# A change to a kernel

A Trainium2 kernel in Tile for eight cores. Each change is traced through the code before it is run; then its result is given, and at the end why.

## The inputs

From the reference program:

~~~python
D_MODEL = 2048
BATCH = 1
SEQ = 256
DEPTH = 2
GRID_W = 64
CTX_LEN = 256
HEAD_DIM = 128
A_Q_HEADS = 8
A_KV_HEADS = 2
B_Q_HEADS = 8
B_KV_HEADS = 2
WINDOW = 128
ATTN_BLOCK = 128
ROPE_THETA = 10000.0
AXIS_DIM = HEAD_DIM // 2
Q_WIDTH = (A_Q_HEADS + B_Q_HEADS) * HEAD_DIM
KV_WIDTH = (A_KV_HEADS + B_KV_HEADS) * HEAD_DIM
ATTN_IN_WIDTH = Q_WIDTH + 2 * KV_WIDTH
HYENA_ORDER = 2
HYENA_IN_WIDTH = (HYENA_ORDER + 1) * D_MODEL
SHORT_CONV = 3
FILTER_EMB = 33
FILTER_HIDDEN = 64
DECAY_TARGET = 1e-2
FAST_DECAY_PCT = 0.3
SLOW_DECAY_PCT = 1.5
MAX_DECAY = math.log(DECAY_TARGET) / FAST_DECAY_PCT
MIN_DECAY = math.log(DECAY_TARGET) / SLOW_DECAY_PCT
D_FF = 4 * D_MODEL
N_MOD = 6
N_ATTN_LAYERS = (DEPTH + 1) // 2
N_HYENA_LAYERS = DEPTH // 2
EPS = 1e-6
kernel_name = 'hybrid_swa_axial_hyena_dit_block'
~~~

The reference program's inputs, by name, type and shape, before any split over the cores:

~~~text
x: bfloat16 [1, 256, 2048]
c: bfloat16 [1, 2048]
ctx: bfloat16 [1, 256, 2048]
c_ctx: bfloat16 [2048]
mod_w: bfloat16 [2, 2048, 12288]
mod_b: bfloat16 [2, 12288]
norm_mix_g: bfloat16 [2, 2048]
norm_mlp_g: bfloat16 [2, 2048]
attn_w_in: bfloat16 [1, 2048, 3072]
attn_w_out: bfloat16 [1, 2048, 2048]
attn_sink: bfloat16 [1, 8]
attn_q_norm: bfloat16 [1, 128]
attn_k_norm: bfloat16 [1, 128]
hy_w_in: bfloat16 [1, 2048, 6144]
hy_b_in: bfloat16 [1, 6144]
hy_conv_w: bfloat16 [1, 3, 6144]
hy_conv_b: bfloat16 [1, 6144]
hy_f_w1: bfloat16 [1, 33, 64]
hy_f_b1: bfloat16 [1, 64]
hy_f_freq1: bfloat16 [1, 64]
hy_f_w2: bfloat16 [1, 64, 64]
hy_f_b2: bfloat16 [1, 64]
hy_f_freq2: bfloat16 [1, 64]
hy_f_w3: bfloat16 [1, 64, 4096]
hy_skip: bfloat16 [1, 2, 2048]
hy_w_out: bfloat16 [1, 2048, 2048]
hy_b_out: bfloat16 [1, 2048]
mlp_w1: bfloat16 [2, 2048, 8192]
mlp_w2: bfloat16 [2, 8192, 2048]
final_g: bfloat16 [2048]
~~~

## The kernel

This version passes the check below. Parts that the changes do not touch are left out, as marked.

~~~python
import contextlib
import math
import ml_dtypes
import numpy as np
import concourse.bass as bass
from concourse import mybir
BF = mybir.dt.bfloat16
F32 = mybir.dt.float32
HF = mybir.dt.float16
ALU = mybir.AluOpType
ACTF = mybir.ActivationFunctionType
AX = mybir.AxisListType
ALL = ("core_a", "core_b", "hbm")
RG = [list(range(8))]
EPS = 1e-6
NEG = -1e30
def input_shard_spec():
    return {
        "norm_mix_g": (None, ALL),
        "norm_mlp_g": (None, ALL),
        "attn_w_out": (None, None, ALL),
        "attn_sink": (None, ("core_b", "hbm")),
# ... lines 23 to 29 left out
def _bf(a):
    return np.ascontiguousarray(np.asarray(a, np.float32)).astype(ml_dtypes.bfloat16)
def _hf(a):
    return np.ascontiguousarray(np.asarray(a, np.float32)).astype(np.float16)
# ... lines 34 to 75 left out
def kernel(tc, ins, outs):
    nc = tc.nc
    V, S, G, PE = nc.vector, nc.scalar, nc.gpsimd, nc.tensor
# ... lines 79 to 81 left out
    with contextlib.ExitStack() as es:
# ... lines 83 to 86 left out
        NW = 23
        DEPTH = 3
# ... lines 89 to 92 left out
        ORDER = mybir.DependencyInfo(mybir.DependencyClass.NoSync, mybir.DependencyReason.DATA)
        SYNC = mybir.DependencyInfo(mybir.DependencyClass.Sync, mybir.DependencyReason.DATA)
        def wtile(shape, dt=BF):
            wn[0] += 1
            return wp.tile(list(shape), dt, name=f"w{wn[0]}", tag="w", bufs=NW)
        def wload(dst, src):
            d = nc.sync.dma_start(out=dst, in_=src)
            if len(wdma) >= DEPTH:
                tc.add_manual_dep(d.ins, wdma[-DEPTH].ins.name, SYNC, reason="weight stream depth")
            while gates:
                tc.add_manual_dep(d.ins, gates.pop().ins.name, SYNC, reason="exchange before weights")
            wdma.append(d)
            for _ in range(2):
                if late:
                    o, i = late.pop(0)
                    e = nc.sync.dma_start(out=o, in_=i)
                    tc.add_manual_dep(e.ins, d.ins.name, ORDER, reason="tables between the weights")
            return d
        def wchunk(src3, a, b):
            t = wtile([128, a, b])
            wload(t[:], src3)
            return t
        def psum(tag, shape):
            return ps.tile(list(shape), F32, name=tag, tag=tag, bufs={"acc": 4, "mm": 2, "sm": 2}[tag])
        warm_src = cp.tile([128, 256], BF, name="warm_src")
        nc.vector.memset(warm_src[:], 0.0)
        def warm(n):
            pt = psum("mm", (128, 256))
            for _ in range(n):
                PE.matmul(pt[:], warm_src[:, 0:128], warm_src[:], start=True, stop=True)
        _n = [0]
        def tmp(shape, dt, tag, bufs=2):
            _n[0] += 1
            return wk.tile(list(shape), dt, name=f"{tag}_{_n[0]}", tag=tag, bufs=bufs)
        def mod_w_chunks(l, j):
            src = ins["mod_w"][l, :, bass.ds(pid * 256 + j * 2048, 256)].rearrange("(p k) c -> p k c", k=16)
            return [wchunk(src[:, h * 8 : h * 8 + 8, :], 8, 256) for h in range(2)]
        def half_chunks(ap):
            v = ap.rearrange("(r h p) c -> h p r c", h=2, p=128)
            return [wchunk(v[h], 8, 256) for h in range(2)]
        def w1_chunks(l, hs=(0, 1), qs=range(4)):
            v = ins["mlp_w1"][l].rearrange("(r h p) c -> h p r c", h=2, p=128)
            return [[wchunk(v[h, :, 2 * i : 2 * i + 2, :], 2, 1024) for i in qs] for h in hs]
        def w2_chunks(l, ks=range(8)):
            v = ins["mlp_w2"][l].rearrange("(k p) c -> k p c", p=128)
            return [wchunk(v[i].unsqueeze(1), 1, 2048) for i in ks]
        ident = cp.tile([128, 128], BF, name="ident")
        crow = cp.tile([128, 2, 16], BF, name="crow")
        S.dma_start(out=crow[:, 0, :], in_=ins["c"][0, :].rearrange("(p k) -> p k", k=16))
        S.dma_start(out=crow[:, 1, :], in_=ins["c_ctx"][:].rearrange("(p k) -> p k", k=16))
        prow = cp.tile([64, 256], BF, name="prow")
        V.memset(prow[:], 0.0)
        def six(ap, n):
            return ap.rearrange("(j c) -> j c", j=n)
        S.dma_start(out=prow[0:6, :], in_=six(ins["mod_b"][0, :], 6)[:, bass.ds(pid * 256, 256)])
        S.dma_start(out=prow[6:12, :], in_=six(ins["mod_b"][1, :], 6)[:, bass.ds(pid * 256, 256)])
        S.dma_start(out=prow[12:14, :], in_=ins["norm_mix_g"][:, :])
        S.dma_start(out=prow[14:16, :], in_=ins["norm_mlp_g"][:, :])
        S.dma_start(out=ident[:], in_=tb["identb"][:, :])
        wm, xin = {}, {}
        def x_load(s, nm, ts=(0, 1)):
            for t in ts:
                xin[s, t] = wtile([128, 2048])
                wload(xin[s, t][:], ins[nm][0, t * 128 : t * 128 + 128, :])
# ... lines 157 to 160 left out
        per = cp.tile([128, 258], BF, name="per")
        ld(out=per[:], in_=tb["per"][bass.ds(pid, 1), :, :].rearrange("o p c -> (o p) c"))
        rope = cp.tile([128, 2, 2, 128], HF, name="rope")
        ld(out=rope[:], in_=tb["rope"][:, :, :, :])
        gqk = cp.tile([128, 2, 128], BF, name="gqk")
# ... lines 166 to 168 left out
        onesf = cp.tile([128, 128], F32, name="onesf")
        V.memset(onesf[:], 1.0)
        onesb = cp.tile([128, 1], BF, name="onesb")
        V.memset(onesb[:], 1.0)
        mhalf = cp.tile([128, 4], F32, name="mhalf")
        V.memset(mhalf[:], -0.5)
        def rsqrt(out, ss, scale):
            n = out.shape[-1]
            a = tmp([128, 4], F32, "rsq_a")
            V.tensor_scalar(a[:, 0:n], ss, scale, EPS, op0=ALU.mult, op1=ALU.add)
            return G.tensor_tensor(out, a[:, 0:n], mhalf[:, 0:n], op=ALU.pow)
        prmT = cp.tile([128, 2, 64], F32, name="prmT")
        def param_cols(lo, hi):
            pp = psum("sm", (128, 2, 64))
            for h in range(2):
                PE.matmul(pp[:, h, 0:hi], prow[0:hi, h * 128 : h * 128 + 128], ident[0:hi, 0:hi], start=True, stop=True)
            V.tensor_copy(prmT[:, :, lo:hi], pp[:, :, lo:hi])
        mods = {}
        def do_mod(l, j, n=1, tag="sm"):
            mod_add(l, j, mod_mm(l, j, n, tag), n)
        def mod_mm(l, j, n=1, tag="sm"):
            ch = wm.pop((l, j))
            pm = psum(tag, (128, 2, 2))
# ... lines 192 to 201 left out
        def mod_add(l, j, pm, n=1):
            m = cp.tile([128, 2, 2], F32, name=f"mod{l}{j}")
            bias = prmT[:, :, l * 6 + j : l * 6 + j + 1]
            if n == 2:
                bias = bias.to_broadcast([128, 2, 2])
            V.tensor_tensor(m[:, :, 0:n], pm[:, :, 0:n], bias, op=ALU.add)
            mods[l, j] = m
        def exchange(dst, src, pattern, kind, stream):
            with tc.collective(replica_groups=RG, shared_outs=[dst[:]], sems=1, stream=stream) as cc:
                (rv,) = cc.sems
                inc = cc.remote_dma_broadcast_einops(dst[:], src, remote_sem=rv, **{kind: pattern})
                cc.wait_inc(rv, inc, acquire=[dst[:]])
                return cc.last_trigger
        def gather(dst, src, stream):
            return exchange(dst, src, "R p f -> S p R f", "repeat", stream)
        def recv(i, h):
            return wk.tile([128, 8, 256], BF, name=f"recv{i}{h}", tag=f"recv{i % 2}{h}", bufs=1)
        kT = wk.tile([128, 512], HF, name="kT")
        qT = wk.tile([128, 2, 256], HF, name="qT")
        vv = wk.tile([128, 4, 128], BF, name="vv")
        xss = cp.tile([128, 2, 2, 2], F32, name="xss")
        xrs = cp.tile([128, 2, 2], F32, name="xrs")
        hT = {}
        xns = {}
        junk = wtile([128, 2048])
        def square(s, t):
            S.activation(junk[:, 0:1024], xin[s, t][:, 0:1024], ACTF.Square, accum_out=xss[:, s, 0, t : t + 1])
            V.scalar_tensor_tensor(
                junk[:, 1024:2048],
                xin[s, t][:, 1024:2048],
                1.0,
                xin[s, t][:, 1024:2048],
                op0=ALU.mult,
                op1=ALU.mult,
                accum_out=xss[:, s, 1, t : t + 1],
            )
        def root(s, t):
            V.tensor_tensor(xss[:, s, 0, t : t + 1], xss[:, s, 0, t : t + 1], xss[:, s, 1, t : t + 1], op=ALU.add)
            rsqrt(xrs[:, s, t : t + 1], xss[:, s, 0, t : t + 1], 1.0 / 2048)
        def norm(s, t):
            d = xns[s, t] = tmp([128, 128], HF, "dx", 4)
            V.tensor_scalar(d[:], ident[:], xrs[:, s, t : t + 1], None, op0=ALU.mult)
        def turn_h(s, h, fill=()):
            hT[s, h] = wtile([128, 8, 256], HF)
            fill = list(fill)
            for r in range(8):
                c = (r * 2 + h) * 128
                pt = psum("mm" if r % 2 else "sm", (128, 256))
                for t in range(2):
                    PE.matmul(pt[:, t * 128 : t * 128 + 128], xin[s, t][:, c : c + 128], xns[s, t][:], start=True, stop=True)
                a_ap = e0r[:, r, h * 2 + s : h * 2 + s + 1]
                s_ap = e0r[:, r, 4 + h * 2 + s : 5 + h * 2 + s]
                if r % 2 == 0:
                    V.tensor_scalar(hT[s, h][:, r, :], pt[:], a_ap, s_ap, op0=ALU.mult, op1=ALU.add)
                else:
                    S.activation(hT[s, h][:, r, :], pt[:], ACTF.Identity, scale=a_ap, bias=s_ap)
                for f in fill[2 * r : 2 * r + 2]:
                    f()
        def kv_mm(out, s, t, h):
            def one(r):
                PE.matmul(
                    out,
                    hT[s, h][:, r, t * 128 : t * 128 + 128],
                    wkv[h][:, r, :, :].rearrange("p a b -> p (a b)"),
                    start=(h == 0 and r == 0),
                    stop=(h == 1 and r == 7),
                )
            return [lambda r=r: one(r) for r in range(8)]
        def run(fs):
            for f in fs:
                f()
        def sqsum(out, in_):
            j = tmp([128, 128], BF, "sqj", 1)
            S.activation(j[:], in_, ACTF.Square, accum_out=out)
        last_root = []
        def rblend(out, ss):
            last_root[:] = [rsqrt(out, ss, 1.0 / 128)]
            V.tensor_scalar(out, out, ff[:, 0:1], ff[:, 1:2], op0=ALU.mult, op1=ALU.add)
        ET = mybir.EngineType
        with tc.manual_schedule(engines={ET.DVE, ET.Pool, ET.PE, ET.Activation}):
            cact = cp.tile([128, 16, 2], HF, name="cact")
            ce = cp.tile([128, 2, 16], F32, name="ce")
# ... lines 284 to 296 left out
            e0 = cp.tile([128, 2, 2, 2], F32, name="e0")
# ... lines 298 to 301 left out
            e0r = cp.tile([128, 8, 8], F32, name="e0r")
# ... lines 303 to 310 left out
                    wload(t[:, :, q, :], src.rearrange("(r h p) c -> h p r c", h=2, p=128)[h])
                wkv.append(t)
            wq = half_chunks(wi[:, bass.ds(pid * 256, 256)])
            ff = cp.tile([128, 2], F32, name="ff")
            G.tensor_copy(ff[:], per[:, 256:258])
            geff = cp.tile([128, 3, 2, 2, 32], HF, name="geff")
            gf = geff[:].rearrange("p q a b c -> p q (a b c)")
            G.tensor_scalar(gf[:, 1:3], gqk[:], ff[:, 0:1], ff[:, 1:2], op0=ALU.mult, op1=ALU.add)
            G.tensor_scalar(gf[:, 1, :], gf[:, 1, :], 128.0**-0.5, 0.0, op0=ALU.mult, op1=ALU.add)
            G.tensor_copy(gf[:, 0, :], gf[:, 1, :])
            rt = cp.tile([128, 2, 2, 3, 2, 2, 32], HF, name="rt")
            ropev = rope[:].rearrange("p t s (a b c) -> p t s a b c", a=2, b=2)
            for t in range(2):
                G.tensor_tensor(
                    rt[:, t, 0].rearrange("p q a b c -> p q (a b c)"),
                    gf,
                    rope[:, t, 0, :].unsqueeze(1).to_broadcast([128, 3, 128]),
                    op=ALU.mult,
                )
                for b in range(2):
                    G.tensor_tensor(
                        rt[:, t, 1, :, :, b],
                        geff[:, :, :, 1 - b],
                        ropev[:, t, 1, :, b].unsqueeze(1).to_broadcast([128, 3, 2, 32]),
                        op=ALU.mult,
                    )
            nsink = cp.tile([128, 2], F32, name="nsink")
            nf = cp.tile([128, 1], F32, name="nf")
            nf1 = cp.tile([128, 1], F32, name="nf1")
            G.tensor_scalar(nf[:], ff[:, 0:1], -NEG, 0.0, op0=ALU.mult, op1=ALU.add)
            G.tensor_scalar(nf1[:], ff[:, 1:2], -1.0, 0.0, op0=ALU.mult, op1=ALU.add)
            square(0, 0)
            turn_h(1, 0)
            root(0, 0)
            turn_h(1, 1)
            square(0, 1)
            root(0, 1)
            norm(0, 0)
            norm(0, 1)
            ckv = [psum("acc", (128, 256)) for _ in range(2)]
            xkv = [psum("acc", (128, 2, 2, 2, 32)) for _ in range(2)]
            def xkv_mm(t, h):
                return kv_mm(xkv[t][:].rearrange("p h a b c -> p (h a b c)"), 0, t, h)
            turn_h(0, 0, kv_mm(ckv[0][:], 1, 0, 0) + kv_mm(ckv[1][:], 1, 1, 0))
            turn_h(0, 1, xkv_mm(0, 0) + xkv_mm(1, 0))
            run(kv_mm(ckv[0][:], 1, 0, 1) + kv_mm(ckv[1][:], 1, 1, 1))
            run(xkv_mm(0, 1) + xkv_mm(1, 1))
            snk = cp.tile([128, 2], BF, name="snk")
            late.append((snk[:], ins["attn_sink"][0:1, :].to_broadcast([128, 2])))
            xown = wk.tile([128, 2, 256], BF, name="xown", tag="xsq", bufs=2)
# ... lines 361 to 370 left out
            fgb = cp.tile([128, 256], BF, name="fgb")
            late.append((fgb[:], ins["final_g"][:].unsqueeze(0).to_broadcast([128, 256])))
            noffs = cp.tile([128, 2], F32, name="noffs")
# ... lines 374 to 378 left out
            fprow = cp.tile([4, 64], BF, name="fprow")
            for k, nm in enumerate(("hy_f_b1", "hy_f_freq1", "hy_f_b2", "hy_f_freq2")):
                late.append((fprow[k : k + 1, :], ins[nm][0:1, :]))
            fw1 = cp.tile([33, 64], BF, name="fw1")
            late.append((fw1[:], ins["hy_f_w1"][0]))
            fw2 = cp.tile([64, 64], BF, name="fw2")
            late.append((fw2[:], ins["hy_f_w2"][0]))
            identf = cp.tile([128, 128], F32, name="identf")
# ... lines 387 to 389 left out
            fw = cp.tile([128, 2, 384], HF, name="fw")
            late.append((fw[:], tb["fw"][:, :, :]))
            iv = cp.tile([96, 4, 256], HF, name="iv")
# ... lines 393 to 396 left out
            w1 = w1_chunks(0, (0,))
            nrq, rqs = {}, {}
            rtq = rt[:].rearrange("p t s q a b c -> p t s q (a b c)")
            kns = {}
            for t in range(2):
                pt = ckv[t]
                kss = tmp([128, 1], F32, "kss")
                sqsum(kss[:], pt[:, 0:128])
                S.activation(vv[:, 2 + t, :], pt[:, 128:256], ACTF.Copy)
                kns[t] = tmp([128, 1], F32, "rk")
                rblend(kns[t][:], kss[:])
            for t in range(2):
                kn = tmp([128, 128], HF, "kn")
                V.scalar_tensor_tensor(
                    kn[:], ckv[t][:, 0:128], kns[t][:, 0:1], gf[:, 2, :], op0=ALU.mult, op1=ALU.mult
                )
                p2 = psum("sm", (128, 128))
                PE.matmul(p2[:], kn[:], ident[:], start=True, stop=True)
                S.activation(kT[:, 256 + t * 128 : 384 + t * 128], p2[:], ACTF.Copy)
            def x_post(t):
                pt = xkv[t]
                pf = pt[:].rearrange("p h a b c -> p h (a b c)")
                kss = tmp([128, 1], F32, "kss")
                sqsum(kss[:], pf[:, 0, :])
                S.activation(vv[:, t, :], pf[:, 1, :], ACTF.Copy)
                rk = tmp([128, 1], F32, "rk")
                rsqrt(rk[:], kss[:], 1.0 / 128)
                ka = tmp([128, 128], HF, "ka")
                kb = tmp([128, 2, 2, 32], HF, "kb")
                V.tensor_tensor(ka[:], pf[:, 0, :], rtq[:, t, 0, 2], op=ALU.mult)
                for b in range(2):
                    V.tensor_tensor(kb[:, :, b], pt[:, 0, :, 1 - b], rt[:, t, 1, 2, :, b], op=ALU.mult)
                V.tensor_tensor(ka[:], ka[:], kb[:].rearrange("p a b c -> p (a b c)"), op=ALU.add)
                V.tensor_scalar(rk[:], rk[:], ff[:, 0:1], ff[:, 1:2], op0=ALU.mult, op1=ALU.add)
                dk = tmp([128, 128], HF, "kn")
                V.tensor_scalar(dk[:], ident[:], rk[:, 0:1], None, op0=ALU.mult)
                p2 = psum("sm", (128, 128))
                PE.matmul(p2[:], ka[:], dk[:], start=True, stop=True)
                S.activation(kT[:, t * 128 : t * 128 + 128], p2[:], ACTF.Copy)
            pqs = {}
            def q_mm(t):
                pt = pqs[t] = psum("acc", (128, 2, 128))
                for h in range(2):
                    for r in range(8):
                        PE.matmul(
                            pt[:].rearrange("p h d -> p (h d)"),
                            hT[0, h][:, r, t * 128 : t * 128 + 128],
                            wq[h][:, r, :],
                            start=(h == 0 and r == 0),
                            stop=(h == 1 and r == 7),
                        )
            q_mm(0)
            x_post(0)
            q_mm(1)
            x_post(1)
            G.tensor_scalar(nsink[:], snk[:], nf1[:, 0:1], nf[:, 0:1], op0=ALU.mult, op1=ALU.add)
        def q_rope(t):
            pt = pqs[t]
            qk = tmp([128, 2, 2, 2, 32], HF, "qk")
            qkf = qk[:].rearrange("p h a b c -> p h (a b c)")
            S.activation(qkf, pt[:], ACTF.Copy)
            ssq = tmp([128, 2], F32, "ssq")
            for h in (0, 1):
                sqsum(ssq[:, h : h + 1], pt[:, h, :])
            ra = tmp([128, 2, 128], HF, "ra")
            rb = tmp([128, 2, 2, 2, 32], HF, "rb")
            V.tensor_tensor(ra[:], qkf, rtq[:, t, 0, 0:2], op=ALU.mult)
            for b in range(2):
                V.tensor_tensor(rb[:, :, :, b], qk[:, :, :, 1 - b], rt[:, t, 1, 0:2, :, b], op=ALU.mult)
            V.tensor_tensor(ra[:], ra[:], rb[:].rearrange("p h a b c -> p h (a b c)"), op=ALU.add)
            p2 = psum("sm", (128, 2, 128))
            for h in range(2):
                PE.matmul(p2[:, h, :], ra[:, h, :], ident[:], start=True, stop=True)
            rqs[t] = tmp([128, 2], F32, "rq")
            nrq[t] = tmp([128, 2], F32, "nrq")
            a = tmp([128, 4], F32, "rsq_a")
            V.tensor_scalar(a[:, 0:2], ssq[:], 1.0 / 128, EPS, op0=ALU.mult, op1=ALU.add)
            G.tensor_tensor(rqs[t][:], a[:, 0:2], mhalf[:, 0:2], op=ALU.pow)
            return p2
        def q_put(t, p2):
            V.tensor_copy(qT[:, :, t * 128 : t * 128 + 128], p2[:])
            V.tensor_scalar(rqs[t][:], rqs[t][:], ff[:, 0:1], ff[:, 1:2], op0=ALU.mult, op1=ALU.add)
            V.tensor_scalar(nrq[t][:], rqs[t][:], -1.0, None, op0=ALU.mult)
        orecv, pts, prs, sts, pTs = [], {}, {}, {}, {}
        def score(h, t):
            pt = pts[h, t] = psum("acc", (128, 512))
            PE.matmul(pt[:], qT[:, h, t * 128 : t * 128 + 128], kT[:], start=True, stop=False)
            o = (1 - t) * 128
            PE.matmul(pt[:, o : o + 128], ident[:], per[:, t * 128 : t * 128 + 128], start=False, stop=True)
        def soft(h, t):
            st = sts[h, t] = tmp([128, 8], F32, "st", 4)
            V.tensor_reduce(st[:, 0:1], pts[h, t][:], axis=AX.X, op=ALU.max)
            V.tensor_scalar(
                st[:, 1:2], st[:, 0:1], nrq[t][:, h : h + 1], nsink[:, h : h + 1], op0=ALU.mult, op1=ALU.min
            )
            pr = prs[h, t] = tmp([128, 512], BF, "pr", 4)
            S.activation(
                pr[:], pts[h, t][:], ACTF.Exp, bias=st[:, 1:2], scale=rqs[t][:, h : h + 1], accum_out=st[:, 2:3]
            )
            S.activation(st[:, 4:5], nsink[:, h : h + 1], ACTF.Exp, scale=-1.0, bias=st[:, 1:2])
        dgs = {}
        def den(h, t):
            st = sts[h, t]
            V.tensor_tensor(st[:, 5:6], st[:, 2:3], st[:, 4:5], op=ALU.add)
            V.reciprocal(st[:, 6:7], st[:, 5:6])
            dg = dgs[h, t] = tmp([128, 128], BF, "dg", 4)
            G.tensor_scalar(dg[:], ident[:], st[:, 6:7], 0.0, op0=ALU.mult, op1=ALU.add)
        def turn(h, t):
            pr, dg = prs[h, t], dgs[h, t]
            if t == 0:
                pTs[h] = tmp([128, 4, 256], BF, "pT")
            p2 = psum("sm", (128, 4, 128))
            for kt in range(4):
                PE.matmul(p2[:, kt, :], pr[:, kt * 128 : kt * 128 + 128], dg[:], start=True, stop=True)
            return p2
        def put(h, t, p2):
            S.activation(pTs[h][:, 0:2, t * 128 : t * 128 + 128], p2[:, 0:2], ACTF.Copy)
            V.tensor_copy(pTs[h][:, 2:4, t * 128 : t * 128 + 128], p2[:, 2:4])
        def weigh(h):
            po = psum("mm", (128, 256))
# ... lines 517 to 521 left out
            else:
                S.activation(osend[:], po[:], ACTF.Copy)
            rv = recv(1, h)
            trig = gather(rv, osend[:], f"e1{h}")
            orecv.append(rv)
            return trig
        fw1f = cp.tile([33, 64], F32, name="fw1f")
        cast = G.tensor_copy(fw1f[:], fw1[:])
        tc.add_manual_dep(cast.ins, last_root[0].ins.name, ORDER, reason="after the norms")
        fw2f = cp.tile([64, 64], F32, name="fw2f")
        cast = G.tensor_copy(fw2f[:], fw2[:])
        tc.add_manual_dep(cast.ins, last_root[0].ins.name, ORDER, reason="after the norms")
        with tc.manual_schedule(engines={ET.DVE, ET.PE}):
            p2 = q_rope(0)
            q_put(0, p2)
            score(0, 0)
            score(1, 0)
            p2 = q_rope(1)
            soft(0, 0)
            q_put(1, p2)
            score(0, 1)
            score(1, 1)
            soft(1, 0)
# ... lines 545 to 562 left out
        xT = cp.tile([128, 2, 256], F32, name="xT")
# ... lines 564 to 571 left out
        fpT = cp.tile([64, 4], F32, name="fpT")
# ... lines 573 to 575 left out
        MAGIC = 12582912.0
        def sin_layer(out, pt, c):
            u = tmp([64, 256], F32, "f_su", 1)
            V.tensor_scalar(u[:], pt, fpT[:, c : c + 1], fpT[:, c + 1 : c + 2], op0=ALU.add, op1=ALU.mult)
            n = tmp([64, 256], F32, "f_sn", 1)
            V.tensor_scalar(n[:], u[:], 1.0 / (2 * math.pi), MAGIC, op0=ALU.mult, op1=ALU.add)
            V.tensor_scalar(n[:], n[:], -MAGIC, None, op0=ALU.add)
            V.scalar_tensor_tensor(u[:], n[:], -2 * math.pi, u[:], op0=ALU.mult, op1=ALU.add)
            V.tensor_scalar(u[:], u[:], math.pi, -math.pi, op0=ALU.min, op1=ALU.max)
            S.activation(out, u[:], ACTF.Sin)
# ... lines 586 to 590 left out
        def filt_sin1():
            p1 = psum("sm", (64, 256))
            PE.matmul(p1[:], fw1f[:], feats[:], start=True, stop=True)
            sin_layer(hid1[:], p1[:], 0)
        def filt_sin2():
            p1 = psum("sm", (64, 256))
            PE.matmul(p1[:], fw2f[:], hid1[:], start=True, stop=True)
            sin_layer(hid2[:], p1[:], 2)
        hf = tmp([128, 2, 2, 256], BF, "P")
        hsq = tmp([128, 2, 2, 256], BF, "P")
        def filt_time():
            for t in range(2):
                p1 = psum("sm", (128, 2, 256))
                PE.matmul(
                    p1[:].rearrange("p o c -> p (o c)"),
                    hid2[:, t * 128 : t * 128 + 128],
                    fw3[:].rearrange("p o c -> p (o c)"),
                    start=True,
                    stop=True,
                )
                V.tensor_tensor(hf[:, t], p1[:], decay[:, t, :].unsqueeze(1).to_broadcast([128, 2, 256]), op=ALU.mult)
                G.tensor_tensor(hsq[:, t], hf[:, t], hf[:, t], op=ALU.mult)
        hn = cp.tile([128, 4], F32, name="hn")
        hrn = cp.tile([128, 4], F32, name="hrn")
        dsk = cp.tile([128, 4, 128], BF, name="dsk")
        def filt_norm():
            pn = psum("sm", (128, 4))
            for o in range(2):
                for h in range(2):
                    for t in range(2):
                        PE.matmul(
                            pn[:, o * 2 + h : o * 2 + h + 1],
                            hsq[:, t, o, h * 128 : h * 128 + 128],
                            onesb[:],
                            start=(t == 0),
                            stop=(t == 1),
                        )
            rsqrt(hn[:], pn[:], 1.0)
            V.reciprocal(hrn[:], hn[:])
            for o in range(2):
                for h in range(2):
                    k = o * 2 + h
                    V.tensor_tensor(hrn[:, k : k + 1], hrn[:, k : k + 1], prmT[:, h, 31 + o : 32 + o], op=ALU.mult)
                    V.tensor_scalar(dsk[:, k, :], ident[:], hrn[:, k : k + 1], None, op0=ALU.mult)
        Hf = cp.tile([96, 2, 4, 256], BF, name="Hf")
        Hn = cp.tile([96, 2, 2, 256], BF, name="Hn")
        def filt_dft(o, g2):
            p1 = psum("sm", (96, 2, 256))
            for g in range(2):
                gg = g2 * 2 + g
                for t in range(2):
                    PE.matmul(
                        p1[:, g, :], fw[:, t, gg * 96 : gg * 96 + 96], hf[:, t, o, :], start=(t == 0), stop=(t == 1)
                    )
            V.tensor_copy(Hf[:, o, 2 * g2 : 2 * g2 + 2, :], p1[:])
            if g2:
                S.activation(Hn[:, o], p1[:], ACTF.Copy, scale=-1.0)
        filt_sin1()
        def Acol(l, gcol, j):
            a = cp.tile([128, 2, 1], F32, name=f"A{l}{j}")
            V.tensor_scalar(a[:], mods[l, j][:, :, 0:1], 1.0, None, op0=ALU.add)
            V.tensor_tensor(a[:], a[:], prmT[:, :, gcol : gcol + 1], op=ALU.mult)
            return a
        def send_shift(l, j):
            snd = cp.tile([128, 2], BF, name=f"shs{l}{j}")
            V.tensor_copy(snd[:], mods[l, j][:, :, 0])
            rv = cp.tile([128, 8, 2], BF, name=f"shr{l}{j}")
            gather(rv, snd[:], f"sh{l}{j}")
            return rv
        class XSend:
            def __init__(self, i, A, g):
                self.i, self.g = i, g
                self.rv = [None, None]
                self.sq = tmp([128, 2, 256], BF, "xsq")
                self.gA = tmp([128, 2, 1], F32, "gA")
                self.xA = tmp([128, 2, 256], F32, "xA", 1)
                V.tensor_tensor(self.gA[:], A[:], g[:, :, 0:1], op=ALU.mult)
                for h in range(2):
                    S.activation(self.xA[:, h, :], xT[:, h, :], ACTF.Copy, scale=A[:, h, 0:1])
            def half(self, h, pt):
                snd = tmp([128, 256], BF, "xsnd")
                V.scalar_tensor_tensor(snd[:], pt, self.gA[:, h, 0:1], self.xA[:, h, :], op0=ALU.mult, op1=ALU.add)
                V.scalar_tensor_tensor(xT[:, h, :], pt, self.g[:, h, 0:1], xT[:, h, :], op0=ALU.mult, op1=ALU.add)
                S.activation(self.sq[:, h, :], xT[:, h, :], ACTF.Square)
                self.rv[h] = recv(self.i, h)
                self.trig = gather(self.rv[h], snd[:], f"e{self.i}{h}")
            def norms(self):
                pss = psum("sm", (128, 2))
                for t in range(2):
                    for h in range(2):
                        PE.matmul(
                            pss[:, t : t + 1],
                            self.sq[:, h, t * 128 : t * 128 + 128],
                            onesb[:],
                            start=(h == 0),
                            stop=(h == 1),
                        )
                sn = tmp([128, 2], F32, "ssn")
                V.tensor_copy(sn[:], pss[:])
                self.sr = tmp([128, 8, 2], F32, "ssr")
                gates.append(gather(self.sr, sn[:], f"s{self.i}"))
# ... lines 692 to 704 left out
        def out_proj(w, rv, xs, mid=None):
            pts = [psum("mm", (128, 256)) for _ in range(2)]
            for hs in range(2):
                for h in range(2):
                    for r in range(8):
                        PE.matmul(
                            pts[h][:],
                            w[hs][:, r, h * 128 : h * 128 + 128],
                            rv[hs][:, r, :],
                            start=(hs == 0 and r == 0),
                            stop=(hs == 1 and r == 7),
                        )
                if hs == 0 and mid:
                    mid()
            for h in range(2):
                xs.half(h, pts[h][:])
            gates.append(xs.trig)
        def bc2(rsb):
            return rsb[:].unsqueeze(1).to_broadcast([128, 2, 256])
        def proj(accs, w_of, n_tiles, rv, hs):
            for n in range(n_tiles):
                for r in range(8):
                    PE.matmul(
                        accs[n // 2][:, n % 2, :],
                        w_of(hs, r, n),
                        rv[hs][:, r, :],
                        start=(n % 2 == 0 and hs == 0 and r == 0),
                        stop=(hs == 1 and r == 7),
                    )
        def mlp_bias(w1, shr, l):
            b1 = cp.tile([128, 8], F32, name=f"b1{l}")
            pb = psum("mm", (128, 8))
            def tile_of(n):
                for hs in range(2):
                    for r in range(8):
                        PE.matmul(
                            pb[:, n : n + 1],
                            w1[hs][r // 2][:, r % 2, n * 128 : n * 128 + 128],
                            shr[:, r, hs : hs + 1],
                            start=(hs == 0 and r == 0),
                            stop=(hs == 1 and r == 7),
                        )
                if n == 7:
                    V.tensor_copy(b1[:], pb[:])
            return b1, tile_of
        hid_ops = []
        def mlp_up(w1, xs, b1, hooks):
            accs = [psum("acc", (128, 2, 256)) for _ in range(4)]
            hid = tmp([128, 8, 256], BF, "hid", 1)
            for hs in range(2):
                for q in range(4):
                    for n in (2 * q, 2 * q + 1):
                        for r in range(8):
                            PE.matmul(
                                accs[q][:, n % 2, :],
                                w1[hs][r // 2][:, r % 2, n * 128 : n * 128 + 128],
                                xs.rv[hs][:, r, :],
                                start=(n % 2 == 0 and hs == 0 and r == 0),
                                stop=(n % 2 == 1 and hs == 1 and r == 7),
                            )
                    if hs:
                        t = tmp([128, 2, 256], F32, "hu")
                        V.tensor_tensor(t[:], accs[q][:], bc2(xs.rsb), op=ALU.mult)
                        u = tmp([128, 2, 256], BF, "mu")
                        for n in (2 * q, 2 * q + 1):
                            S.activation(u[:, n % 2], t[:, n % 2], ACTF.Relu, bias=b1[:, n : n + 1])
                        eng = V if q == 3 else G
                        hid_ops.append(eng.tensor_tensor(hid[:, 2 * q : 2 * q + 2, :], u[:], u[:], op=ALU.mult))
                    hooks.get((hs, q), lambda: None)()
                if hs == 0:
                    xs.scale()
            return hid
        def reduce(rv):
            pt = psum("sm", (128, 256))
            for r in range(8):
                PE.matmul(pt[:], ident[:], rv[:, r, :], start=(r == 0), stop=(r == 7))
            return pt
        def mlp_down(w2, hid, i, after_first, after_send=None):
            res = []
            def down(pt, h, q, ks):
                for d in (2 * q, 2 * q + 1):
                    c = (d * 2 + h) * 128
                    for k in ks:
                        PE.matmul(
                            pt[:, d % 2, :],
                            w2[k][:, 0, c : c + 128],
                            hid[:, k, :],
                            start=(d % 2 == 0 and k == 0),
                            stop=(d % 2 == 1 and k == 7),
                        )
# ... lines 795 to 819 left out
            return res
        do_mod(0, 3, 1, "acc")
        sh03 = send_shift(0, 3)
        do_mod(0, 4, 1, "acc")
        do_mod(0, 2, 1, "acc")
        xs = XSend(2, Acol(0, 14, 4), mods[0, 2])
        warm(6)
        out_proj(wo, orecv, xs, filt_sin2)
        w1[1] += w1_chunks(0, (1,), (2, 3))[0]
        b1, bias = mlp_bias(w1, sh03, 0)
        bias(0)
        bias(1)
        xs.norms()
        bias(2)
        w2 = w2_chunks(0)
        wm[0, 5] = mod_w_chunks(0, 5)
        for j in (1, 0):
# ... lines 837 to 839 left out
        for j in (2, 0, 1):
            hw[j] = half_chunks(hv[:, bass.ds(pid * 256 + j * 2048, 256)])
        hooks = {
            (0, 0): lambda: (filt_time(), bias(3)),
            (0, 1): lambda: (filt_dft(0, 0), bias(4)),
            (0, 2): lambda: (filt_norm(), bias(5)),
            (0, 3): lambda: (filt_dft(0, 1), bias(6), bias(7)),
            (1, 0): lambda: (filt_dft(1, 0), do_mod(0, 5)),
            (1, 1): lambda: (filt_dft(1, 1), do_mod(1, 1)),
            (1, 3): lambda: do_mod(1, 0),
        }
        hid = mlp_up(w1, xs, b1, hooks)
        sh10 = send_shift(1, 0)
        xs = XSend(4, Acol(1, 13, 1), mods[0, 5])
        def mod12():
            wm[1, 2] = mod_w_chunks(1, 2)
        res = mlp_down(w2, hid, 3, lambda r: xs.half(0, reduce(r)[:]), mod12)
        JS = (2, 0, 1)
        def hw_of(hs, r, n):
            return hw[JS[n // 2]][hs][:, r, (n % 2) * 128 : (n % 2) * 128 + 128]
        accs = [psum("acc", (128, 2, 256)) for _ in range(3)]
        def proj1(n):
            for r in range(8):
                PE.matmul(
                    accs[n // 2][:, n % 2, :], hw_of(0, r, n), xs.rv[0][:, r, :], start=(n % 2 == 0 and r == 0), stop=False
                )
        b6 = cp.tile([128, 6], F32, name="b6")
        pb6 = psum("mm", (128, 8))
        def bias6(ns):
            for n in ns:
                for hs in range(2):
                    for r in range(8):
                        PE.matmul(
                            pb6[:, n : n + 1],
                            hw_of(hs, r, n),
                            sh10[:, r, hs : hs + 1],
                            start=(hs == 0 and r == 0),
                            stop=(hs == 1 and r == 7),
                        )
# ... lines 879 to 894 left out
        ones16 = cp.tile([128, 128], HF, name="ones16")
        G.memset(ones16[:], 1.0)
        bd = cp.tile([128, 2, 128], HF, name="bd")
        cw = cp.tile([128, 2, 3, 3, 128], HF, name="cw")
        for j in (2, 0, 1):
            for h in range(2):
                for k in range(3):
                    i = 19 + 3 * k + j
                    d = G.tensor_scalar(cw[:, h, j, k, :], ident[:], prmT[:, h, i : i + 1], 0.0, op0=ALU.mult, op1=ALU.add)
                    tc.add_manual_dep(d.ins, hid_ops[-2].ins.name, ORDER, reason="after the first MLP")
        wsum = cp.tile([128, 2, 3], F32, name="wsum")
# ... lines 906 to 908 left out
        def u_bias(q):
            j = JS[q]
            b = tmp([128, 2], F32, "mb", 3)
            V.tensor_tensor(b[:], b6[:, 2 * q : 2 * q + 2], prmT[:, :, 16 + j], op=ALU.add)
            t = uts[q] = tmp([128, 2, 258], HF, "ut", 3)
            G.tensor_scalar(t[:, :, 0], b[:], -1.0, 0.0, op0=ALU.mult, op1=ALU.add)
            G.tensor_scalar(t[:, :, 257], b[:], -1.0, 0.0, op0=ALU.mult, op1=ALU.add)
            b2 = ubs[q] = tmp([128, 2], F32, "mb2", 3)
            G.tensor_tensor(b2[:], b[:], wsum[:, :, j], op=ALU.mult)
            G.tensor_tensor(b2[:], b2[:], prmT[:, :, 28 + j], op=ALU.add)
        def u_scale(q):
            V.tensor_tensor(uts[q][:, :, 1:257], accs[q][:], bc2(xs.rsb), op=ALU.mult)
        def u_conv(q, h):
            j = JS[q]
            p = psum("sm", (128, 256))
            for k in range(3):
                PE.matmul(p[:], cw[:, h, j, k, :], uts[q][:, h, k : k + 256], start=(k == 0), stop=(k == 2))
            o = wk.tile([128, 256], BF, name=f"u{j}{h}")
            S.activation(o[:], p[:], ACTF.Identity, bias=ubs[q][:, h : h + 1])
            us[j, h] = o
# ... lines 929 to 944 left out
        def proj2(q):
            for n in (2 * q, 2 * q + 1):
                for r in range(8):
                    PE.matmul(accs[q][:, n % 2, :], hw_of(1, r, n), xs.rv[1][:, r, :], start=False, stop=(r == 7 and n % 2 == 1))
        class Conv:
            def __init__(self, o, h, gate, z=None, zt=None):
                self.z, self.o, self.h, self.gate, self.zt = z, o, h, gate, zt
            def turn(self):
                p1 = psum("sm", (128, 2, 128))
                for t in range(2):
                    PE.matmul(p1[:, t, :], self.z[:, t * 128 : t * 128 + 128], ident[:], start=True, stop=True)
                self.zt = tmp([128, 2, 128], BF, "zt")
                V.tensor_copy(self.zt[:], p1[:])
            def fwd(self):
# ... lines 959 to 963 left out
                X = tmp([96, 4, 128], BF, "X")
                S.activation(X[:], p2[:], ACTF.Copy)
                hs = slice(h * 128, h * 128 + 128)
                P = self.P = tmp([96, 4, 2, 128], BF, "P")
# ... lines 968 to 1028 left out
        gb = cp.tile([128, 2, 1], F32, name="gb")
# ... lines 1030 to 1033 left out
        warm(16)
        out_proj(hwo, zr, xs)
        b1, bias = mlp_bias(w1, sh13, 1)
        bias(0)
        bias(1)
        xs.norms()
        bias(2)
        w2 += w2_chunks(1, range(2, 8))
        wm[1, 5] = mod_w_chunks(1, 5)
        hooks = {
            (0, 0): lambda: bias(3),
            (0, 1): lambda: bias(4),
            (0, 2): lambda: bias(5),
            (0, 3): lambda: (bias(6), bias(7)),
            (1, 2): lambda: do_mod(1, 5),
        }
        hid = mlp_up(w1, xs, b1, hooks)
        frv = []
        fss = cp.tile([128, 2, 2], F32, name="fss")
        dg5 = cp.tile([128, 2, 128], HF, name="dg5")
        for h in range(2):
            V.tensor_scalar(dg5[:, h, :], ident[:], mods[1, 5][:, h, 0:1], None, op0=ALU.mult)
        xnat = tmp([128, 2, 2, 128], F32, "xA", 1)
        for h in range(2):
            p1 = psum("sm", (128, 2, 128))
            for t in range(2):
                PE.matmul(p1[:, t, :], xT[:, h, t * 128 : t * 128 + 128], identf[:], start=True, stop=True)
# ... lines 1061 to 1108 left out
~~~

## The check

Each version is built for the chip and then run in the instruction-level simulator with its race detector on. The run must end, and the outputs must be finite and agree with the reference within bounds. A version can fail by a data race, a semaphore race, a deadlock, NaN or inf, wrong values, a read of memory that it has not written, or a refusal by the build. The simulator fills memory that was never written with NaN and refuses most reads of bytes that still belong to an earlier tile. Tile gives a tile its slot at its first write; tiles of one tag take their slots in the order in which the code first writes them, while other ready work may be reordered; a deadlock over slots is found when the kernel is built.

## Change 1, to the kernel above

~~~diff
--- before.py
+++ after.py
@@ -235,6 +235,11 @@
                 op1=ALU.mult,
                 accum_out=xss[:, s, 1, t : t + 1],
             )
+        def square_pool(s, t):
+            G.scalar_tensor_tensor(
+                junk[:], xin[s, t][:], 1.0, xin[s, t][:], op0=ALU.mult, op1=ALU.mult, accum_out=xss[:, s, 0, t : t + 1]
+            )
+            rsqrt(xrs[:, s, t : t + 1], xss[:, s, 0, t : t + 1], 1.0 / 2048)
         def root(s, t):
             V.tensor_tensor(xss[:, s, 0, t : t + 1], xss[:, s, 0, t : t + 1], xss[:, s, 1, t : t + 1], op=ALU.add)
             rsqrt(xrs[:, s, t : t + 1], xss[:, s, 0, t : t + 1], 1.0 / 2048)
@@ -311,6 +316,13 @@
                     wload(t[:, :, q, :], src.rearrange("(r h p) c -> h p r c", h=2, p=128)[h])
                 wkv.append(t)
             wq = half_chunks(wi[:, bass.ds(pid * 256, 256)])
+            turn_h(1, 0)
+            turn_h(1, 1)
+            square_pool(0, 0)
+            square(0, 1)
+            root(0, 1)
+            norm(0, 0)
+            norm(0, 1)
             ff = cp.tile([128, 2], F32, name="ff")
             G.tensor_copy(ff[:], per[:, 256:258])
             geff = cp.tile([128, 3, 2, 2, 32], HF, name="geff")
@@ -339,22 +351,14 @@
             nf1 = cp.tile([128, 1], F32, name="nf1")
             G.tensor_scalar(nf[:], ff[:, 0:1], -NEG, 0.0, op0=ALU.mult, op1=ALU.add)
             G.tensor_scalar(nf1[:], ff[:, 1:2], -1.0, 0.0, op0=ALU.mult, op1=ALU.add)
-            square(0, 0)
-            turn_h(1, 0)
-            root(0, 0)
-            turn_h(1, 1)
-            square(0, 1)
-            root(0, 1)
-            norm(0, 0)
-            norm(0, 1)
             ckv = [psum("acc", (128, 256)) for _ in range(2)]
-            xkv = [psum("acc", (128, 2, 2, 2, 32)) for _ in range(2)]
-            def xkv_mm(t, h):
-                return kv_mm(xkv[t][:].rearrange("p h a b c -> p (h a b c)"), 0, t, h)
+            xkv = {}
+            def xkv_mm(t):
+                xkv[t] = psum("acc", (128, 2, 2, 2, 32))
+                out = xkv[t][:].rearrange("p h a b c -> p (h a b c)")
+                run(kv_mm(out, 0, t, 0) + kv_mm(out, 0, t, 1))
             turn_h(0, 0, kv_mm(ckv[0][:], 1, 0, 0) + kv_mm(ckv[1][:], 1, 1, 0))
-            turn_h(0, 1, xkv_mm(0, 0) + xkv_mm(1, 0))
-            run(kv_mm(ckv[0][:], 1, 0, 1) + kv_mm(ckv[1][:], 1, 1, 1))
-            run(xkv_mm(0, 1) + xkv_mm(1, 1))
+            turn_h(0, 1, kv_mm(ckv[0][:], 1, 0, 1) + kv_mm(ckv[1][:], 1, 1, 1))
             snk = cp.tile([128, 2], BF, name="snk")
             late.append((snk[:], ins["attn_sink"][0:1, :].to_broadcast([128, 2])))
             xown = wk.tile([128, 2, 256], BF, name="xown", tag="xsq", bufs=2)
@@ -405,11 +409,13 @@
                 S.activation(vv[:, 2 + t, :], pt[:, 128:256], ACTF.Copy)
                 kns[t] = tmp([128, 1], F32, "rk")
                 rblend(kns[t][:], kss[:])
-            for t in range(2):
+            def ctx_k(t):
                 kn = tmp([128, 128], HF, "kn")
                 V.scalar_tensor_tensor(
                     kn[:], ckv[t][:, 0:128], kns[t][:, 0:1], gf[:, 2, :], op0=ALU.mult, op1=ALU.mult
                 )
+                return kn
+            def ctx_turn(t, kn):
                 p2 = psum("sm", (128, 128))
                 PE.matmul(p2[:], kn[:], ident[:], start=True, stop=True)
                 S.activation(kT[:, 256 + t * 128 : 384 + t * 128], p2[:], ACTF.Copy)
@@ -430,6 +436,8 @@
                 V.tensor_scalar(rk[:], rk[:], ff[:, 0:1], ff[:, 1:2], op0=ALU.mult, op1=ALU.add)
                 dk = tmp([128, 128], HF, "kn")
                 V.tensor_scalar(dk[:], ident[:], rk[:, 0:1], None, op0=ALU.mult)
+                return ka, dk
+            def x_turn(t, ka, dk):
                 p2 = psum("sm", (128, 128))
                 PE.matmul(p2[:], ka[:], dk[:], start=True, stop=True)
                 S.activation(kT[:, t * 128 : t * 128 + 128], p2[:], ACTF.Copy)
@@ -445,38 +453,53 @@
                             start=(h == 0 and r == 0),
                             stop=(h == 1 and r == 7),
                         )
+            def q_rope(t):
+                pt = pqs[t]
+                qk = tmp([128, 2, 2, 2, 32], HF, "qk")
+                qkf = qk[:].rearrange("p h a b c -> p h (a b c)")
+                S.activation(qkf, pt[:], ACTF.Copy)
+                ssq = tmp([128, 2], F32, "ssq")
+                for h in (0, 1):
+                    sqsum(ssq[:, h : h + 1], pt[:, h, :])
+                ra = tmp([128, 2, 128], HF, "ra")
+                rb = tmp([128, 2, 2, 2, 32], HF, "rb")
+                V.tensor_tensor(ra[:], qkf, rtq[:, t, 0, 0:2], op=ALU.mult)
+                for b in range(2):
+                    V.tensor_tensor(rb[:, :, :, b], qk[:, :, :, 1 - b], rt[:, t, 1, 0:2, :, b], op=ALU.mult)
+                V.tensor_tensor(ra[:], ra[:], rb[:].rearrange("p h a b c -> p h (a b c)"), op=ALU.add)
+                rqs[t] = tmp([128, 2], F32, "rq")
+                nrq[t] = tmp([128, 2], F32, "nrq")
+                a = tmp([128, 4], F32, "rsq_a")
+                V.tensor_scalar(a[:, 0:2], ssq[:], 1.0 / 128, EPS, op0=ALU.mult, op1=ALU.add)
+                G.tensor_tensor(rqs[t][:], a[:, 0:2], mhalf[:, 0:2], op=ALU.pow)
+                return ra
+            def q_turn(ra):
+                p2 = psum("sm", (128, 2, 128))
+                for h in range(2):
+                    PE.matmul(p2[:, h, :], ra[:, h, :], ident[:], start=True, stop=True)
+                return p2
+            def q_put(t, p2):
+                V.tensor_copy(qT[:, :, t * 128 : t * 128 + 128], p2[:])
+                V.tensor_scalar(rqs[t][:], rqs[t][:], ff[:, 0:1], ff[:, 1:2], op0=ALU.mult, op1=ALU.add)
+                V.tensor_scalar(nrq[t][:], rqs[t][:], -1.0, None, op0=ALU.mult)
             q_mm(0)
-            x_post(0)
+            kn0, kn1 = ctx_k(0), ctx_k(1)
+            ctx_turn(0, kn0)
+            ctx_turn(1, kn1)
+            ra0 = q_rope(0)
             q_mm(1)
-            x_post(1)
+            p2 = q_turn(ra0)
+            xkv_mm(0)
+            q_put(0, p2)
+            ra1 = q_rope(1)
+            p2 = q_turn(ra1)
+            xkv_mm(1)
+            q_put(1, p2)
+            kd0 = x_post(0)
+            x_turn(0, *kd0)
+            kd1 = x_post(1)
+            x_turn(1, *kd1)
             G.tensor_scalar(nsink[:], snk[:], nf1[:, 0:1], nf[:, 0:1], op0=ALU.mult, op1=ALU.add)
-        def q_rope(t):
-            pt = pqs[t]
-            qk = tmp([128, 2, 2, 2, 32], HF, "qk")
-            qkf = qk[:].rearrange("p h a b c -> p h (a b c)")
-            S.activation(qkf, pt[:], ACTF.Copy)
-            ssq = tmp([128, 2], F32, "ssq")
-            for h in (0, 1):
-                sqsum(ssq[:, h : h + 1], pt[:, h, :])
-            ra = tmp([128, 2, 128], HF, "ra")
-            rb = tmp([128, 2, 2, 2, 32], HF, "rb")
-            V.tensor_tensor(ra[:], qkf, rtq[:, t, 0, 0:2], op=ALU.mult)
-            for b in range(2):
-                V.tensor_tensor(rb[:, :, :, b], qk[:, :, :, 1 - b], rt[:, t, 1, 0:2, :, b], op=ALU.mult)
-            V.tensor_tensor(ra[:], ra[:], rb[:].rearrange("p h a b c -> p h (a b c)"), op=ALU.add)
-            p2 = psum("sm", (128, 2, 128))
-            for h in range(2):
-                PE.matmul(p2[:, h, :], ra[:, h, :], ident[:], start=True, stop=True)
-            rqs[t] = tmp([128, 2], F32, "rq")
-            nrq[t] = tmp([128, 2], F32, "nrq")
-            a = tmp([128, 4], F32, "rsq_a")
-            V.tensor_scalar(a[:, 0:2], ssq[:], 1.0 / 128, EPS, op0=ALU.mult, op1=ALU.add)
-            G.tensor_tensor(rqs[t][:], a[:, 0:2], mhalf[:, 0:2], op=ALU.pow)
-            return p2
-        def q_put(t, p2):
-            V.tensor_copy(qT[:, :, t * 128 : t * 128 + 128], p2[:])
-            V.tensor_scalar(rqs[t][:], rqs[t][:], ff[:, 0:1], ff[:, 1:2], op0=ALU.mult, op1=ALU.add)
-            V.tensor_scalar(nrq[t][:], rqs[t][:], -1.0, None, op0=ALU.mult)
         orecv, pts, prs, sts, pTs = [], {}, {}, {}, {}
         def score(h, t):
             pt = pts[h, t] = psum("acc", (128, 512))
@@ -500,7 +523,7 @@
             V.tensor_tensor(st[:, 5:6], st[:, 2:3], st[:, 4:5], op=ALU.add)
             V.reciprocal(st[:, 6:7], st[:, 5:6])
             dg = dgs[h, t] = tmp([128, 128], BF, "dg", 4)
-            G.tensor_scalar(dg[:], ident[:], st[:, 6:7], 0.0, op0=ALU.mult, op1=ALU.add)
+            V.tensor_scalar(dg[:], ident[:], st[:, 6:7], None, op0=ALU.mult)
         def turn(h, t):
             pr, dg = prs[h, t], dgs[h, t]
             if t == 0:
@@ -532,13 +555,9 @@
         cast = G.tensor_copy(fw2f[:], fw2[:])
         tc.add_manual_dep(cast.ins, last_root[0].ins.name, ORDER, reason="after the norms")
         with tc.manual_schedule(engines={ET.DVE, ET.PE}):
-            p2 = q_rope(0)
-            q_put(0, p2)
             score(0, 0)
             score(1, 0)
-            p2 = q_rope(1)
             soft(0, 0)
-            q_put(1, p2)
             score(0, 1)
             score(1, 1)
             soft(1, 0)
@@ -734,19 +753,19 @@
         def mlp_bias(w1, shr, l):
             b1 = cp.tile([128, 8], F32, name=f"b1{l}")
             pb = psum("mm", (128, 8))
-            def tile_of(n):
-                for hs in range(2):
+            def part(hs, ns):
+                for n in ns:
                     for r in range(8):
                         PE.matmul(
                             pb[:, n : n + 1],
                             w1[hs][r // 2][:, r % 2, n * 128 : n * 128 + 128],
                             shr[:, r, hs : hs + 1],
-                            start=(hs == 0 and r == 0),
-                            stop=(hs == 1 and r == 7),
+                            start=(hs == 0 and n == 0 and r == 0),
+                            stop=(hs == 1 and n == 7 and r == 7),
                         )
-                if n == 7:
-                    V.tensor_copy(b1[:], pb[:])
-            return b1, tile_of
+                    if hs and n == 7:
+                        V.tensor_copy(b1[:], pb[:])
+            return b1, part
         hid_ops = []
         def mlp_up(w1, xs, b1, hooks):
             accs = [psum("acc", (128, 2, 256)) for _ in range(4)]
@@ -827,10 +846,9 @@
         out_proj(wo, orecv, xs, filt_sin2)
         w1[1] += w1_chunks(0, (1,), (2, 3))[0]
         b1, bias = mlp_bias(w1, sh03, 0)
-        bias(0)
-        bias(1)
+        bias(0, range(0, 4))
         xs.norms()
-        bias(2)
+        bias(0, range(4, 8))
         w2 = w2_chunks(0)
         wm[0, 5] = mod_w_chunks(0, 5)
         for j in (1, 0):
@@ -840,10 +858,10 @@
         for j in (2, 0, 1):
             hw[j] = half_chunks(hv[:, bass.ds(pid * 256 + j * 2048, 256)])
         hooks = {
-            (0, 0): lambda: (filt_time(), bias(3)),
-            (0, 1): lambda: (filt_dft(0, 0), bias(4)),
-            (0, 2): lambda: (filt_norm(), bias(5)),
-            (0, 3): lambda: (filt_dft(0, 1), bias(6), bias(7)),
+            (0, 0): filt_time,
+            (0, 1): lambda: filt_dft(0, 0),
+            (0, 2): lambda: (filt_norm(), bias(1, range(0, 4))),
+            (0, 3): lambda: (filt_dft(0, 1), bias(1, range(4, 8))),
             (1, 0): lambda: (filt_dft(1, 0), do_mod(0, 5)),
             (1, 1): lambda: (filt_dft(1, 1), do_mod(1, 1)),
             (1, 3): lambda: do_mod(1, 0),
@@ -1034,17 +1052,14 @@
         warm(16)
         out_proj(hwo, zr, xs)
         b1, bias = mlp_bias(w1, sh13, 1)
-        bias(0)
-        bias(1)
+        bias(0, range(0, 4))
         xs.norms()
-        bias(2)
+        bias(0, range(4, 8))
         w2 += w2_chunks(1, range(2, 8))
         wm[1, 5] = mod_w_chunks(1, 5)
         hooks = {
-            (0, 0): lambda: bias(3),
-            (0, 1): lambda: bias(4),
-            (0, 2): lambda: bias(5),
-            (0, 3): lambda: (bias(6), bias(7)),
+            (0, 2): lambda: bias(1, range(0, 4)),
+            (0, 3): lambda: bias(1, range(4, 8)),
             (1, 2): lambda: do_mod(1, 5),
         }
         hid = mlp_up(w1, xs, b1, hooks)
~~~

### Trace

1. The diff, hunk by hunk.
 - a. New `square_pool`: a Pool `scalar_tensor_tensor` over 2048 columns into `junk`, with `accum_out` into `xss[:, s, 0, t]`, then `rsqrt` into `xrs`.
 - b. `turn_h(1, ·)`, the squares and `norm(0, ·)` move ahead of the `ff`/`geff`/`rt` Pool work; `square(0, 0)`/`root(0, 0)` become `square_pool(0, 0)`.
 - c. `xkv` becomes a dict, its "acc" tiles made inside `xkv_mm(t)`; the fill of `turn_h(0, 1)` is now the ckv h=1 half.
 - d. The context loop splits into `ctx_k`/`ctx_turn`; `x_post` splits off `x_turn`.
 - e. `q_rope`/`q_put` move into the first manual block, with `q_turn` split off; the order of calls is new.
 - f. `den` builds `dg` on DVE instead of Pool.
 - g. The second manual block loses its rope calls.
 - h. `mlp_bias` becomes `part(hs, ns)`, with one `start` and one `stop` for the whole `pb` tile; both callers change.

2. Hunk a, bytes. Is everything `square_pool(0, 0)` reads written? `xin[0, 0]` is [128, 2048] bf16 from `x_load`. `mhalf` is memset earlier. `rsqrt` reads `xss[:, 0, 0, 0:1]`, the very column named in `accum_out`. The old `root` added `xss[:, 0, 1, 0]`, which is now unwritten for t=0; `root(0, 0)` is gone, so nothing printed reads that column. The sum covers all 2048 columns and the scale is still 1/2048.

3. Hunk a, `junk`. Pool writes `junk[:]`, then `square(0, 1)` writes 0:1024 on ScalarE and 1024:2048 on DVE. Those are overlapping writes by three engines to one tile, and Tile tracks write-after-write and adds the semaphores. DVE's `tensor_scalar` in `rsqrt` waits for Pool's accumulator output, then Pool's `pow` waits for DVE. Pool's queue holds nothing between them, so no loop forms.

4. Hunk a, legality. The operands are SBUF only, so the rule that GpSimd has no PSUM access is kept. The Trainium skill does not say whether a Pool `scalar_tensor_tensor` may give an accumulator output; on DVE the same form stands in `square`. No printed line refuses or confirms it, so it stays an open risk.

5. Hunk b, "w" slots. Before: the wq chunks, then `hT[1,0]`, `hT[1,1]`, `hT[0,0]`, `hT[0,1]`. After: the same first-write order, because no `wload` lies between the old and new places. `hT` is 8·256·2 = 4096 bytes per partition, as the weight tiles are. `norm(0, t)` takes its "dx" tiles in the same order.

6. Hunk c, the fills. `turn_h(0, 0)` runs 16 closures, two per r: r=0 and r=1 (fills 0–3), then on to r=7 (fills 14, 15), covering both ckv tiles for h=0. `turn_h(0, 1)` runs the 16 of h=1, reading `hT[1, 1]` and `wkv[1]`, both present. `start` falls on h=0, r=0 and `stop` on h=1, r=7 of each tile. The two tiles are separate banks.

7. "acc" has four slots: ckv0→0, ckv1→1, pq0→2, pq1→3, xkv0→0, xkv1→1, then scores (0,0)→2, (1,0)→3, (0,1)→0, (1,1)→1. Can `xkv_mm(0)` wait for ever on slot 0? The readers of ckv0 are `sqsum`, the `vv` copy and `ctx_k(0)`, all emitted before it. `score(0, 0)` needs pq0's readers, which are the ScalarE copy and squares in `q_rope(0)`. The last two scores need `x_post(0)` and `x_post(1)`, already emitted.

8. Hunk e, the in-order queues.
 PE: q_mm(0), ctx_turn 0 and 1, q_mm(1), q_turn(ra0), xkv_mm(0), q_turn(ra1), xkv_mm(1), x_turn 0, x_turn 1.
 DVE: ctx_k 0 and 1, rope 0, q_put 0, rope 1, q_put 1, x_post 0, x_post 1.
 `q_turn(ra0)` needs rope 0, which needs pq0. `q_put(0)` needs that turn and Pool's `pow`. `q_turn(ra1)` needs rope 1 behind `q_put(0)`. Each wait points to an earlier call in the code. ScalarE runs the ctx squares, two kT copies, rope 0, rope 1, then `x_post` work; none needs a later call.

9. "sm" with two slots: ctx turns 0 and 1, q turn 0, q turn 1, x turn 0, x turn 1. q turn 0 waits on the kT copy of ctx turn 0; q turn 1 on that of ctx turn 1; x turn 0 on `q_put(0)`; x turn 1 on `q_put(1)`. Each release precedes its taker.

10. The small tags. "kn": kn0, kn1, dk0, dk1; dk0 needs `ctx_turn(0)`, already on PE. "rk": kns0, kns1, then the two x tiles, after `ctx_k` read them. "rsq_a": two context, two q, two x, each released by a Pool `pow`. "rq" and "nrq" have two tiles in two slots. `nrq`, `rqs` and `rtq` are defined before `q_rope`, and `pqs[t]` is set by `q_mm(t)` first.

11. Could the late table loads close a loop with the longer life of `wkv`? `xkv_mm(1)` now releases `wkv` and `hT[0, ·]` later. The weight stream may wait for those slots, with `snk` behind it, but the only Pool reader of `snk` is `nsink`, the last Pool line of the block. The `fw1f` cast is placed after the block and reads a load that comes from `late`. It carries a NoSync edge to `last_root[0]`, still the pow of context tile 1. No xkv or rope instruction reads what it writes. kT gets 256:512 from the context and 0:256 from x before any score, so all 512 columns are written.

12. Hunk f. `dg` has the same value, ident times 1/denominator. The form with a `[P, 1]` scalar and `None` stands in `norm`. PE reads `dg` in `turn`, a tracked read-after-write. The order of calls in the second block is partly left out; `den` already had two DVE instructions at its place, so the third adds no new wait direction.

13. Hunk h. Does one `start` for eight columns keep the sums right? The Trainium skill's PSUM page states that `first_mm` clears the bits of the whole 2 KiB bank in the written quadrants, and that a matmul without it overwrites where the bit is clear and adds where it is set. n=0, hs=0, r=0 clears; column 0 then adds r=1..7. Column 1, r=0 finds a clear bit, overwrites and sets it; columns 4 and 7 likewise in the second call. The hs=1 calls then add eight more terms to each column. The output spans 128 partitions, so all four quadrants are cleared. The old per-column `start` would have wiped the bits of half-done columns here; the changed condition is what makes the split valid.

14. Could another column run before the clearing matmul? All are PE writes to one tile, and n=0, r=0 needs only `w1[0][0]` and `shr`, no later input than any other hs=0 matmul. The hs=1 calls come in hooks (0, 2) and (0, 3), after both hs=0 calls. `b1` is copied at hs=1, n=7 in hook (0, 3); its first reader is the Relu in trip hs=1, q=0. `pb` keeps one of the two "mm" slots over the same stretch as before. In layer 1 the hooks cover 0–3 and 4–7, so all columns are complete.

15. Weighing. No missing write, slot loop or lost accumulation was found. The riskiest new access is the Pool accumulator feeding `xrs[:, 0, 0]`; the matching column in `rsqrt(xrs[:, s, t : t + 1], xss[:, s, 0, t : t + 1], 1.0 / 2048)` closes its data flow. Whether the builder accepts that form on Pool remains the main doubt. For `pb`, `start=(hs == 0 and n == 0 and r == 0)` closes the question. The version is expected to pass.

Verdict before the run: it passes the check (chance of passing: 73 in 100).

### Result

The version was refused by the build.

~~~text
ValueError: I-347: Engine Pool is invalid for TensorScalarPtr instruction. Must be DVE. A scalar_tensor_tensor runs only on the Vector engine (DVE), and the compiler refuses the program. Use nc.vector.scalar_tensor_tensor
~~~

## Trying a fix

The build refuses a `scalar_tensor_tensor` issued on Pool; the message calls the instruction `TensorScalarPtr` and allows it on DVE only. The one printed line that does this is `G.scalar_tensor_tensor(` in the new `square_pool`, reached by `square_pool(0, 0)`. Step 4 doubted only the accumulator output, but the message objects to the instruction itself, so dropping `accum_out` would not help. All other printed `scalar_tensor_tensor` calls are on `V`, and the other Pool calls are `tensor_tensor`, `tensor_scalar`, `tensor_copy` or `memset`. The repair must give the same full-row sum on a legal engine. A Pool product would still need a separate DVE reduction over 2048 columns, so moving this one instruction to `V` is the smaller cure; the `pow` stays on Pool.

~~~diff
--- before.py
+++ after.py
@@ -237,5 +237,5 @@
             )
         def square_pool(s, t):
-            G.scalar_tensor_tensor(
+            V.scalar_tensor_tensor(
                 junk[:], xin[s, t][:], 1.0, xin[s, t][:], op0=ALU.mult, op1=ALU.mult, accum_out=xss[:, s, 0, t : t + 1]
             )
~~~

The DVE form with `accum_out` already stands in `square`, and the sum still covers 2048 columns at scale 1/2048. The instruction queues on DVE after the context turns and before `square(0, 1)`; it needs only `xin[0, 0]`, and the overlapping `junk` writes are ordered by Tile. It adds no tile. What remains is a fault that the refusal hid, in the new order of ropes and turns or in the bias split; slots and accumulation flags trace clean. Chance of passing: 83 in 100.

The patched version passed the check.

The run confirms that with the instruction on `V` the version builds and passes the check; the patched version was not run on a chip. The patch cures the fault. It gives up the Pool square, and it does not bring back the split of tile 0's square between ScalarE and DVE, which the change had already dropped: DVE takes all 2048 columns. The name `square_pool` no longer fits. That a Pool product "would still need a separate DVE reduction" is false: in `square`, `S.activation` sums through `accum_out`. `square(0, 0)` with `root(0, 0)` is another place to mend.

## Why change 1 failed

A `scalar_tensor_tensor` exists on the Vector engine only; the rule comes from the build's message. Operands, shapes and timing play no part in it. Before the change these lines were protected because `square` put its ScalarE half through `activation` and its other half through `V.scalar_tensor_tensor`, so no such instruction was issued on `G`.

On a chip. The build refuses this version, so no program exists and nothing reaches a chip.

The trace in hindsight. Step 4 met the right instruction and doubted the wrong property. It asked about memory and "whether a Pool `scalar_tensor_tensor` may give an accumulator output", and so took the operation itself to exist on Pool. Step 15 carried the same doubt and forecast a pass over it.

The printed code gave a hint but no rule: every other printed `scalar_tensor_tensor` is on `V` (`square`, `ctx_k`, `sin_layer`, `XSend.half`), while the compute calls on `G` are `tensor_tensor`, `tensor_scalar`, `tensor_copy` and `memset`. The Trainium skill's page on VectorE names `scalar_tensor_tensor` among the operations that it treats, which is a hint of the same kind.

Step 3 reads the overlapping `junk` writes and the Pool-to-DVE-to-Pool chain as the code states them, but for an instruction that could not be built. In the patched version the chain starts on DVE, and only the `pow` is on Pool. The slot counts of steps 5, 7, 9 and 10 and the `has_written` argument of step 13 agree with the code. The patched version leaves hunks b to h as they are, and it passes.

To carry over. When a change moves an instruction to another engine, check that the engine has that operation at all before checking memories and operands; a `scalar_tensor_tensor` belongs on the Vector engine only.
